# A change to a kernel

A Trainium2 kernel in raw Bass. Each change is traced through the code before it is run; then its result is given, and at the end why.

## The inputs

From the reference program:

~~~python
D_MODEL = 1024
BATCH = 1
SEQ = 512
DEPTH = 1
CHUNK = 64
QBLK = 128
N_HEADS_A = 4
HEAD_DIM_A = 64
V_DIM_A = 2 * HEAD_DIM_A
ATTN_WIDTH = N_HEADS_A * V_DIM_A
CONV_WIDTH = D_MODEL // 2
CONV_K = 31
N_REL_BUCKETS = 32
REL_MAX_DIST = 128
N_GROUPS = 8
EXPERTS_PER_GROUP = 8
N_EXPERTS = N_GROUPS * EXPERTS_PER_GROUP
TOP_K = 2
D_EXPERT = D_MODEL // 2
MOE_BLK = 128
EPS = 1e-6
Q_COLS = N_HEADS_A * 2 * HEAD_DIM_A
K_COLS = N_HEADS_A * 2 * HEAD_DIM_A
V_COLS = ATTN_WIDTH
GLU_COLS = 2 * CONV_WIDTH
GATE_COLS = 2 * D_MODEL
IN_COLS = Q_COLS + K_COLS + V_COLS + GLU_COLS + GATE_COLS
kernel_name = "hybrid_diffattn_conformer_hmoe_block"
_drawn_inputs = setup_inputs
def setup_inputs(seed: int = 0) -> dict:
    key = jax.random.key(seed)
    ks = jax.random.split(key, 26)
    def nrm(k, shape, scale):
        return jax.random.normal(k, shape, jnp.float32) * scale
    L, D = DEPTH, D_MODEL
    return {
        "x": nrm(ks[0], (BATCH, SEQ, D), 1.0),
        "w_in": nrm(ks[1], (L, D, IN_COLS), D ** -0.5),
        "lambda_q1": nrm(ks[2], (L, HEAD_DIM_A), 0.1),
        "lambda_k1": nrm(ks[3], (L, HEAD_DIM_A), 0.1),
        "lambda_q2": nrm(ks[4], (L, HEAD_DIM_A), 0.1),
        "lambda_k2": nrm(ks[5], (L, HEAD_DIM_A), 0.1),
        "g_subln": 1.0 + nrm(ks[6], (L, V_DIM_A), 0.02),
        "rel_bias": nrm(ks[7], (N_REL_BUCKETS, N_HEADS_A), 0.2),
        "w_attn_up": nrm(ks[8], (L, ATTN_WIDTH, D), ATTN_WIDTH ** -0.5),
        "w_dw": nrm(ks[9], (L, CONV_K, CONV_WIDTH), CONV_K ** -0.5),
        "b_dw": nrm(ks[10], (L, CONV_WIDTH), 0.02),
        "g_conv_ln": 1.0 + nrm(ks[11], (L, CONV_WIDTH), 0.02),
        "b_conv_ln": nrm(ks[12], (L, CONV_WIDTH), 0.02),
        "w_conv_pw2": nrm(ks[13], (L, CONV_WIDTH, D), CONV_WIDTH ** -0.5),
        "b_conv_pw2": nrm(ks[14], (L, D), 0.02),
        "w_out": nrm(ks[15], (L, D, D), D ** -0.5),
        "g_mix": 1.0 + nrm(ks[16], (L, D), 0.02),
        "g_ffn": 1.0 + nrm(ks[17], (L, D), 0.02),
        "w_router_group": nrm(ks[18], (L, D, N_GROUPS), D ** -0.5),
        "b_router_group": nrm(ks[19], (L, N_GROUPS), 0.01),
        "w_router_expert": nrm(ks[20], (L, D, N_EXPERTS), D ** -0.5),
        "b_router_expert": nrm(ks[21], (L, N_EXPERTS), 0.01),
        "w_exp_gate": nrm(ks[22], (L, N_EXPERTS, D, D_EXPERT), D ** -0.5),
        "w_exp_up": nrm(ks[23], (L, N_EXPERTS, D, D_EXPERT), D ** -0.5),
        "w_exp_down": nrm(ks[24], (L, N_EXPERTS, D_EXPERT, D), D_EXPERT ** -0.5),
        "g_final": 1.0 + nrm(ks[25], (D,), 0.02),
    }
def setup_inputs(seed=0):
    import zlib
    import numpy as np
    out = dict(_drawn_inputs(seed))
    spreads = {}
    factors = {'g_subln': 10.534,
     'g_conv_ln': 13.082,
     'b_conv_ln': 13.62,
     'b_conv_pw2': 10.194,
     'b_router_group': 25.118,
     'b_router_expert': 30.363,
     'g_final': 7.924,
     'lambda_k2': 2.728,
     'g_ffn': 5.582}
    for name, (base, spread) in spreads.items():
        noise = np.random.default_rng([zlib.crc32(name.encode()), seed]).standard_normal(out[name].shape)
        drawn = base * np.exp(spread * noise) if base else spread * noise
        out[name] = __import__('jax').numpy.asarray(drawn.astype(out[name].dtype))
    for name, factor in factors.items():
        out[name] = (out[name] * factor).astype(out[name].dtype)
    return out
~~~

## The kernel

This version passes the check below. Parts that the changes do not touch are left out, as marked.

~~~python
import math
from contextlib import ExitStack
import numpy as np
import concourse.bass as bass
from concourse import mybir
F32 = mybir.dt.float32
I32 = mybir.dt.int32
U32 = mybir.dt.uint32
F32R = mybir.dt.float32r
ALU = mybir.AluOpType
ACT = mybir.ActivationFunctionType
X = mybir.AxisListType.X
P = 128
SEQ, D = 512, 1024
T = SEQ // P
KD = D // P
# ... lines 17 to 19 left out
KC = CW // P
# ... lines 21 to 23 left out
GROUPS, EPG = 8, 8
NE = GROUPS * EPG
DE = 512
BLK = 32
NG = P // BLK
NBUF = 3
LEAD = NBUF
STATIC = 4096.0
MAXPOS = 162
# ... lines 33 to 35 left out
QCOLS = D // NG
# ... lines 37 to 53 left out
for _n, _w in [("ident", P), ("ones", P), ("pos", BLK), ("slot", 1), ("bucket", 5 * P), ("before", P), ("block", MAXPOS),
               ("flip", P), ("lane8", EPG), ("mask", P), ("turn", MAXPOS), ("class_before", NE), ("class_of", NBUF),
               ("class", 1), ("base", 1), ("expert", 1), ("blocks_min", 1), ("movable", 1), ("tie_row", NE), ("tie", 1),
               ("opposite", 1), ("pos_static", BLK)]:
# ... lines 58 to 73 left out
def constants():
# ... lines 75 to 82 left out
    put("before", p < np.arange(P)[None])
    put("ones", np.ones((P, P)))
    put("pos", np.tile(np.arange(BLK), (P, 1)))
    put("slot", p % BLK - BLK * LEAD)
# ... lines 87 to 105 left out
    put("expert", (number % GROUPS * EPG + number // GROUPS)[:, None])
    put("pos_static", np.tile(STATIC + np.arange(BLK), (P, 1)))
    put("lane8", np.tile(np.arange(EPG), (P, 1)))
# ... lines 109 to 140 left out
AT = {key: n for n, key in enumerate(PLAN)}
CHUNKS = ["glu_b", "glu_a", "q", "k", "v", "g0", "g1", "g2", "g3", "pw2", "up", "o0"]
# ... lines 143 to 145 left out
PLACE = {"glu_b": 0, "glu_a": 1, "q": 0, "k": 1, "v": 0, "g0": 1, "g1": 0, "g2": 1, "g3": 0,
# ... lines 147 to 157 left out
def conv_groups():
    done, groups = [0] * KC, []
    def take(n, upto):
        group = []
        for _ in range(n):
            c = min(range(upto), key=lambda i: done[i])
            group.append((done[c], c))
            done[c] += 1
# ... lines 166 to 171 left out
CONV_AT = {op: n for n, op in enumerate(op for group in CONV for op in group)}
def block_kernel(nc, a, out):
    def ap(name):
        return a[name]
    bias_dram = nc.dram_tensor("bias_rows", [HEADS, 5 * P], F32, kind="Internal").ap()
    with ExitStack() as ctx:
# ... lines 178 to 185 left out
        def sem(name):
            return ctx.enter_context(nc.semaphore(name))
# ... lines 188 to 201 left out
        weights = sb("weights", [P, 6 * NBUF, 4, DE])
# ... lines 203 to 217 left out
        router_w = sb("router_w", [P, (KD + 1) * (GROUPS + NE)])
        w_r = router_w[:, 0:KD * (GROUPS + NE)].rearrange("p (c n) -> p c n", c=KD)
        b_r = router_w[:, KD * (GROUPS + NE):]
        vec = sb("vec", [P, NVEC])
        taps = sb("taps", [P, KC, TAPS])
        def const(name, rows=P):
            at, w = CONST[name]
            return consts[0:rows, at:at + w]
# ... lines 226 to 267 left out
        onehot2 = working(2 * T * BLK).rearrange("p (t k s) -> p t k s", t=T, k=2)
        onehots = [working(T * BLK).rearrange("p (t s) -> p t s", t=T) for _ in range(NBUF)]
        rows_sb = working(QCOLS)
        hTb = working(QCOLS)
        gsig, act, actT = working(P), working(P), working(P)
        y_sb = [working(QCOLS) for _ in range(NBUF)]
        w_rows = [router_w[:, 0:SEQ], g_ffn[:, 0:SEQ], g_ffn[:, SEQ:2 * SEQ]]
        g_fin = weights[:, 0, 0:2, :].rearrange("p a n -> p (a n)")
# ... lines 276 to 290 left out
        def late_temp(*shape, rows=P):
            return split_view(working(math.prod(shape))[0:rows], shape)
        NR = GROUPS + NE
        logits = split_view(g_ffn[:, 0:T * NR], (T, NR))
        sel = late_temp(T, GROUPS, EPG)
        hot_e = [split_view(onehot2.rearrange("p t k s -> p (t k s)"), (T, NE)), split_view(w_rows[2][:, 0:T * NE], (T, NE))]
        hot_sum = split_view(y_sb[1], (T, NE))
        hot_c = split_view(w_rows[2][:, T * NE:2 * T * NE], (T, NE))
        own, first_b = late_temp(MAXPOS, rows=NE), late_temp(P, rows=NE)
        row_key, cmp, perm, perm_t = (late_temp(NE, rows=NE) for _ in range(4))
        order_cmp, load_hot, nblk_b = (late_temp(NE, rows=NE) for _ in range(3))
        ps_all = ps("all", [P, 8, 512])
        pair_a, ps_s, pair_b, pair_c = (ps_all[:, 2 * n:2 * n + 2, :] for n in range(4))
        bank = [pair_a[:, 0, :], pair_a[:, 1, :], pair_b[:, 0, :]]
        ps_t, ps_o, ps_oT = pair_b[:, 1, :], pair_c[:, 0, :], pair_c[:, 1, :]
        e1_inverse = ps_s[:, 0, 0:1]
        ln_rstd = ps_oT
        conv_sum = [ps_s[:, 0, :], ps_s[:, 1, :], ps_t[:, :], ps_o[:, :]]
# ... lines 309 to 314 stand in the diff
        LAST = (2, 3, 0, 1)
        pairs = [pair_a, ps_s, pair_b, pair_c]
        def rows_of(t):
            return pairs[t].rearrange("p a n -> p (a n)")
        hx_bank = [ps_t, ps_o, ps_oT, ps_s[:, 0, :], ps_s[:, 1, :], bank[2], ps_t, ps_o]
        def xT_bank(n):
            return (pair_a, pair_b)[n // 2 % 2][:, n % 2, :]
# ... lines 322 to 325 left out
        in_x = [sem(f"in_x{t}") for t in range(T)]
# ... lines 327 to 357 left out
        hot_ready, count_done, rank_done = sem("hot_ready"), sem("count_done"), sem("rank_done")
        ranks_in, ranked = sem("ranks_in"), sem("ranked")
        nblk_ready, turns_done = sem("nblk_ready"), sem("turns_done")
        first_ready, first_done = sem("first_ready"), sem("first_done")
        tables_in, tables_done = sem("tables_in"), sem("tables_done")
        xT_done, xT_ready = sem("xT_done"), sem("xT_ready")
        d_spread, d_done, w_spread, w_done, list_ready = (sem("d_spread"), sem("d_done"), sem("w_spread"), sem("w_done"),
# ... lines 365 to 370 stand in the diff
        hTb_done, hTb_ready = sem("hTb_done"), sem("hTb_ready")
        gsig_ready, act_ready = sem("gsig_ready"), sem("act_ready")
        actT_done, actT_ready = sem("actT_done"), sem("actT_ready")
        y_ready = sem("y_ready")
        listed, place_free = sem("listed"), sem("place_free")
        loop_v = sem("loop_v")
        in_gfin = sem("in_gfin")
        step_done, z_ready, z_sq, z_rms, fin_ready, out_done = sem("step_done"), sem("z_ready"), sem("z_sq"), sem("z_rms"), sem("fin_ready"), sem("out_done")
        col = [0]
        def cols(n):
# ... lines 381 to 383 left out
        ssq, rms, rstd = cols(T), cols(T), cols(T)
        lam_dot, lam_e, neg_lam, gsub = cols(2), cols(2), cols(1), cols(1)
        nmax, esum, eratio = cols(4), cols(2 * HEADS * T), cols(2)
        osq, orms, orstd, esum_rec = cols(HEADS * T), cols(HEADS * T), cols(HEADS * T), cols(HEADS * T)
        ssq2, rms2, rstd2 = cols(T), cols(T), cols(T)
        ssq3, rms3, rstd3 = cols(T), cols(T), cols(T)
        wts = cols(2 * T)
        dest = cols(2 * T)
        def small_temp(*shape, rows=P):
            return split_view(cols(math.prod(shape))[0:rows], shape)
        static_at = small_temp(T, NBUF)
        g_e, hot_g, hot_1, hot_2, le = (small_temp(T, EPG) for _ in range(5))
        gbest, code, m1, m2, d_e, gden, eden = (small_temp(T) for _ in range(7))
        ekey, rank_e, eblk, expert_r, blocks, used = (small_temp(1, rows=NE) for _ in range(6))
        unused, first_pos, turn_lo, turn_hi, rounds, own_turns = (small_temp(1, rows=NE) for _ in range(6))
        load_no, load_next, free_after = (small_temp(1, rows=NE) for _ in range(3))
        own_hot, ecmp = small_temp(NBUF, rows=NE), small_temp(SEQ // BLK, rows=NE)
        first_of, rank_of, steps_of, pos_of, slot_of = (small_temp(2 * T) for _ in range(5))
        steps = hot_c.rearrange("p t e -> p (t e)")[:, 0:2 * T * (SEQ // BLK)].rearrange("p (j n) -> p j n", j=2 * T)
        tables = consts[0:1, BUCKET:BUCKET + NTABLE].bitcast(I32)
        loads_at = tables[:, 0:MAXPOS]
# ... lines 405 to 418 left out
        def static_expert(n):
            return slice(NE - 1 - n, NE - n)
        def expert_of(n):
            o = NE - 1 - n
            return o % GROUPS * EPG + o // GROUPS
# ... lines 424 to 428 left out
        def chunk_ready(eng, name):
            before = [c for c in CHUNKS[:CHUNKS.index(name)] if PLACE[c] == PLACE[name]]
            eng.wait_ge(in_ring[PLACE[name]], 16 * (len(before) + 1))
        def tile_ready(eng, kind, m):
            eng.wait_ge(tile_done, AT[kind, m] + 1)
        def copied(kind, m):
            return bank_out[AT[kind, m] % NBANK]
        def tile_out(eng, kind, m):
            eng.wait_ge(copied(kind, m), AT[kind, m] // NBANK + 1)
        def bank_of(kind, m):
            return bank[AT[kind, m] % NBANK]
        STEPS = HEADS * T
# ... lines 441 to 447 stand in the diff
                src = {"g_mix": "g_mix", "b_pw2": "b_conv_pw2", "b_dw": "b_dw", "g_ln": "g_conv_ln",
                       "b_ln": "b_conv_ln", "g_sub": "g_subln"}[name]
# ... lines 450 to 457 stand in the diff
                if name == "up":
                    tile_ready(sp, *PIECE_TILE[-1])
                elif before:
                    tile_ready(sp, *LAST_TILE[before[-1]])
                if name in ("up", "pw2"):
                    src = ap("w_attn_up" if name == "up" else "w_conv_pw2")[0].rearrange("(c p) n -> p c n", p=P)
                    sp.dma_start(chunk(name), src).then_inc(in_ring[PLACE[name]], 16)
                else:
                    sp.dma_start(chunk(name), chunk_src[name]).then_inc(in_ring[PLACE[name]], 16)
                if name == "glu_b":
                    sp.dma_start(consts[:, P:], ap("consts")[:, P:]).then_inc(in_const2, 16)
                    for j, lam in enumerate(("lambda_q1", "lambda_k1", "lambda_q2", "lambda_k2")):
                        sp.dma_start(lam_in[:, j, :], ap(lam)[0].partition_broadcast(P)).then_inc(in_bcast, 16)
                if name == "q":
                    sp.dma_start(g_ffn[:, :], ap("g_ffn")[0].partition_broadcast(P)).then_inc(in_router, 16)
                    sp.dma_start(b_r[:, 0:GROUPS], ap("b_router_group")[0].partition_broadcast(P)).then_inc(in_router, 16)
                    sp.dma_start(b_r[:, GROUPS:], ap("b_router_expert")[0].partition_broadcast(P)).then_inc(in_router, 16)
                    sp.dma_start(w_r[:, :, 0:GROUPS],
                                 ap("w_router_group")[0].rearrange("(p c) n -> p c n", c=KD)).then_inc(in_router, 16)
                    sp.dma_start(w_r[:, :, GROUPS:],
# ... lines 478 to 481 left out
            def load_third(base, i, e):
                at = slice(base + 2 * i, base + 2 * i + 2) if isinstance(base, int) else bass.ds(base + 2 * i, 2)
                dst = weights[:, at, :, :]
                if i < 2:
                    sp.dma_start(dst.rearrange("p a c n -> p (a c n)"),
                                 (wg, wu)[i][e].rearrange("e p n -> (e p) n")).then_inc(in_w[i], 16)
                else:
                    sp.dma_start(dst.rearrange("p a c n -> p a (c n)"),
                                 wd[e].rearrange("e p h n -> (e p) h n")).then_inc(in_w[i], 16)
            def load_first(n, i):
                if n:
                    sp.wait_ge(in_w[i], 16 * n)
                load_third(6 * n, i, slice(expert_of(n), expert_of(n) + 1))
# ... lines 495 to 497 left out
            for t in range(T):
                sp.dma_start(x[:, t, :], ap("x")[0, t * P:(t + 1) * P, :]).then_inc(in_x[t], 16)
            load_first(0, 1)
            tile_ready(sp, *LAST_TILE["up"])
            load_first(0, 2)
            tile_ready(sp, "out", 2 * T - 1)
            load_first(0, 0)
            load_first(1, 1)
# ... lines 506 to 514 stand in the diff
                base = sp.value_load(base_at[0:1, bass.ds(n, 1)], min_val=0, max_val=6 * (NBUF - 1))
                free = sp.value_load(free_at[0:1, bass.ds(n, 1)], min_val=1, max_val=MAXPOS)
                return bass.ds(e, 1), base, free
            def load_gate_up(n, e, base, free):
                sp.wait_ge(in_w[0], 16 * n)
                sp.wait_ge(gu_done, free)
                sp.sem_inc(place_free, 1)
                load_third(base, 0, e)
                sp.wait_ge(in_w[1], 16 * n)
                load_third(base, 1, e)
            def load_down(n, e, base, free):
                sp.wait_ge(down_done, free)
                sp.wait_ge(in_w[2], 16 * n)
                load_third(base, 2, e)
            n_loads = sp.value_load(loads_i, min_val=NBUF + 1, max_val=NE)
# ... lines 530 to 533 left out
            last = sp.value_load(last_round, min_val=2, max_val=ROUNDS - 1)
            sp.wait_ge(gu_done, NBUF * last + 1)
            sp.dma_start(g_fin, ap("g_final").partition_broadcast(P)).then_inc(in_gfin, 16)
            for n, t in enumerate(LAST):
# ... lines 538 to 541 left out
        def _(pool):
# ... lines 543 to 555 left out
            for n in range(len(PIECES)):
# ... lines 557 to 560 left out
                if n == 3:
                    pool.wait_ge(bias_out, 16)
                    for h in range(HEADS):
                        row = bias_dram[h, 0:SEQ]
                        pool.dma_start(strip[:, h, :],
                                       bass.AP(tensor=row.tensor, offset=row.offset, ap=[[1, P], [1, SEQ]]))\
# ... lines 567 to 570 left out
            def wide_part(name, j, high, n, low):
                pool.wait_ge(high, n)
                at = slice(j * P, (j + 1) * P)
# ... lines 574 to 596 left out
        def _(act_e):
            n_link = [0]
            def link(ins):
                n_link[0] += 1
                ins.then_inc(link_s, 1)
                act_e.wait_ge(link_s, n_link[0])
# ... lines 603 to 606 left out
            for t in range(T):
                if t % 2 == 0:
                    act_e.wait_ge(in_x[t + 1], 16)
# ... lines 610 to 637 left out
            for n, (name, m) in enumerate(GLU):
# ... lines 639 to 675 left out
            def keep_o(s):
                act_e.wait_ge(o_done, s + 1)
                act_e.activation(o_raw[:, s, :], ps_o[:, 0:P], ACT.Copy).then_inc(o_copied, 1)
                if s >= 2:
                    act_e.wait_ge(o_sq, s - 1)
                act_e.activation(osq_junk[:, s % 2, :], ps_o[:, 0:P], ACT.Square,
                                 scale=VD ** -0.5, accum_out=osq[:, s:s + 1]).then_inc(o_sq, 1)
            def silu(c):
                act_e.wait_ge(ln_ready, c + 1)
                act_e.activation(conv[:, c, :], conv[:, c, :], ACT.Silu,
# ... lines 686 to 719 left out
            def wide_high_part(name, j, high):
                chunk_ready(act_e, name)
                at = slice(j * P, (j + 1) * P)
# ... lines 723 to 781 left out
            act_e.activation(g_e, g_e, ACT.Exp).then_inc(g_exp, 1)
            act_e.wait_ge(e_exp_in, 1)
            act_e.activation(d_e, d_e, ACT.Exp).then_inc(e_exp, 1)
            def copy_rows(p):
                act_e.wait_ge(rows_done, p + 1)
                act_e.activation(rows_sb, ps_rows[:, 0:QCOLS], ACT.Copy).then_inc(rows_ready, 1)
            def rows_to_block(p):
# ... lines 789 to 796 stand in the diff
                act_e.activation(actT, ps_actT[:, 0:P], ACT.Copy).then_inc(actT_ready, 1)
                if more:
                    rows_to_block(p + 1)
                else:
                    act_e.activation(rms3[:, 0:1], eps_col, ACT.Sqrt, bias=eps_col).then_inc(table_set, 1)
                act_e.wait_ge(down_done, p + 1)
                act_e.activation(y_sb[c], ps_y[:, 0:QCOLS], ACT.Copy).then_inc(y_ready, 1)
            copy_rows(0)
            rows_to_block(0)
            position(0, 0)
            position(1, 1)
            for done, banks, rows in ((d_done, ps_d, d_list), (w_done, ps_w, w_list)):
                for k in range(2):
                    act_e.wait_ge(done, k + 1)
                    act_e.activation(rows[:, k, :], banks[:, k, :], ACT.Copy).then_inc(list_ready, 1)
            position(2, 2)
            act_e.wait_ge(listed, 1)
            last = act_e.value_load(last_round, min_val=2, max_val=ROUNDS - 1)
            with act_e.Fori(1, last) as r:
                for c in range(NBUF):
                    position(NBUF * r + c, c)
            for c in range(NBUF):
                position(NBUF * last + c, c, more=c < NBUF - 1)
# ... lines 820 to 822 left out
            for n, t in enumerate(LAST):
# ... lines 824 to 829 left out
        def _(dve):
            n_link = [0]
            def link(ins):
                n_link[0] += 1
                ins.then_inc(link_v, 1)
                dve.wait_ge(link_v, n_link[0])
            dve.memset(small[:, 511:512], EPS).then_inc(eps_set, 1)
            def square_x(t):
                dve.wait_ge(in_x[t], 16)
# ... lines 839 to 899 left out
            def add_bias(s):
# ... lines 901 to 903 left out
                link(dve.tensor_tensor(
                    ps_s[:, :, 0:n], ps_s[:, :, 0:n],
                    strip[:, h, SEQ - n:SEQ].unsqueeze(1).to_broadcast([P, 2, n]), ALU.add))
# ... lines 907 to 988 left out
            for t in range(T):
                dve.wait_ge(in_x[t], 32)
# ... lines 991 to 1004 left out
            NR = GROUPS + NE
            dve.wait_ge(logits_done, 1)
            lg = ps_s[:, 0, 0:T * NR].rearrange("p (t n) -> p t n", n=NR)
            link(dve.tensor_tensor(logits, lg, b_r.unsqueeze(1).to_broadcast([P, T, NR]), ALU.add))
            def over(v, n):
                return v.unsqueeze(2).to_broadcast([P, v.shape[1], n])
            def first_max(values, best, code, hot):
                link(dve.tensor_reduce(best, values, X, ALU.max))
                link(dve.tensor_tensor(hot, values, over(best, EPG), ALU.is_equal))
                link(dve.scalar_tensor_tensor(out=hot, in0=hot, scalar=-float(EPG), in1=lane8, op0=ALU.mult, op1=ALU.add))
                link(dve.tensor_reduce(code, hot, X, ALU.min))
                link(dve.tensor_tensor(hot, hot, over(code, EPG), ALU.is_equal))
            lane8 = const("lane8").unsqueeze(1).to_broadcast([P, T, EPG])
            first_max(logits[:, :, 0:GROUPS], gbest, code, hot_g)
            dve.tensor_tensor(g_e, logits[:, :, 0:GROUPS], over(gbest, EPG), ALU.subtract).then_inc(g_exp_in, 1)
            group_hot = hot_g.unsqueeze(3).to_broadcast([P, T, GROUPS, EPG])
            link(dve.tensor_tensor(sel, logits[:, :, GROUPS:].rearrange("p t (g j) -> p t g j", g=GROUPS), group_hot,
                                   ALU.mult))
            link(dve.tensor_reduce(le, sel.rearrange("p t g j -> p t j g"), X, ALU.add))
            first_max(le, m1, code, hot_1)
# ... lines 1025 to 1034 stand in the diff
            numbers, ones_e = const("block", NE), const("ones", NE)
            def static_places():
                at = slice(NE - NBUF, NE)
                link(dve.scalar_tensor_tensor(out=static_at, in0=hot_sum[:, :, at], scalar=STATIC, in1=ranks[:, :, at],
                                              op0=ALU.mult, op1=ALU.add))
            def static_onehot(p):
                pos = const("pos_static").unsqueeze(1).to_broadcast([P, T, BLK])
                dve.tensor_tensor(onehots[p], over(static_at[:, :, NBUF - 1 - p], BLK), pos,
                                  ALU.is_equal).then_inc(hot_b, 1)
            def rank_experts():
# ... lines 1045 to 1050 left out
                link(dve.tensor_scalar(ecmp, numbers[:, 0:SEQ // BLK], float(BLK), ps_t[0:NE, 0:1], ALU.mult, ALU.is_lt))
# ... lines 1052 to 1081 left out
            def take_loads():
# ... lines 1083 to 1085 left out
                link(dve.tensor_scalar(loads_at, ps_loads[0:1, 0:MAXPOS], 1.0, None, ALU.max))
                dve.engine_nop().then_inc(listed, 1)
            def place_rows():
                for k in range(2):
                    link(dve.tensor_tensor(hot_c, hot_e[k], ranks, ALU.mult))
                    link(dve.tensor_reduce(rank_of.rearrange("p (t k) -> p t k", k=2)[:, :, k], hot_c, X, ALU.add))
                    link(dve.tensor_tensor(hot_c, hot_e[k],
                                           ps_tables[:, 64:64 + NE].unsqueeze(1).to_broadcast([P, T, NE]), ALU.mult))
                    link(dve.tensor_reduce(first_of.rearrange("p (t k) -> p t k", k=2)[:, :, k], hot_c, X, ALU.add))
                link(dve.tensor_scalar(slot_of, rank_of, 1.0 / BLK, None, ALU.mult))
                link(dve.tensor_tensor(steps, over(slot_of, SEQ // BLK),
                                       const("block")[:, 0:SEQ // BLK].unsqueeze(1).to_broadcast([P, 2 * T, SEQ // BLK]),
# ... lines 1098 to 1102 left out
                link(dve.scalar_tensor_tensor(out=slot_of, in0=steps_of, scalar=-float(BLK), in1=rank_of,
                                              op0=ALU.mult, op1=ALU.add))
                link(dve.scalar_tensor_tensor(out=dest, in0=pos_of, scalar=float(BLK), in1=slot_of,
                                              op0=ALU.mult, op1=ALU.add))
                dve.tensor_scalar(dest, dest, -float(BLK * LEAD), None, ALU.add).then_inc(loop_v, 1)
# ... lines 1108 to 1116 left out
            def spread(rows, values, made):
                for k in range(2):
                    one = values.rearrange("p (t k) -> p t k", k=2)[:, :, k]
                    dve.tensor_tensor(rows[:, k, :].rearrange("p (t s) -> p t s", t=T), over(one, P),
                                      ident.unsqueeze(1).to_broadcast([P, T, P]), ALU.mult).then_inc(made, 1)
            hot_k = onehot2.rearrange("p t k s -> p (t k) s")
            def next_onehot(c, p):
                dve.wait_ge(loop_v, 2 * p + 1)
                dve.wait_ge(hot_b, p + LEAD - 1)
                dve.tensor_tensor(hot_k, over(dest, BLK), pos8, ALU.is_equal).then_inc(loop_v, 1)
                dve.wait_ge(loop_v, 2 * p + 2)
                dve.tensor_tensor(onehots[c], onehot2[:, :, 0, :], onehot2[:, :, 1, :], ALU.add).then_inc(hot_b, 1)
                dve.tensor_scalar(dest, dest, -float(BLK), None, ALU.add).then_inc(loop_v, 1)
            def weigh_slots(p, c):
                dve.wait_ge(loop_w, 3 * p + 1)
                dve.wait_ge(w_ready, p + 1)
# ... lines 1133 to 1137 left out
                dve.tensor_tensor(w_rows[c], w_rows[c], ps_second, ALU.add).then_inc(w_ready, 1)
                dve.tensor_scalar(slot_at, slot_at, float(BLK), None, ALU.add).then_inc(loop_w, 1)
            def add_half(number, half, banks):
                dve.wait_ge(sums_done, number)
                for g in range(NG):
                    rows = add_rows(2 * g + half)
                    ins = dve.tensor_tensor(rows, rows, banks[g].rearrange("p (t s) -> p t s", t=T), ALU.add)
                ins.then_inc(sums_added, 1)
            def gate_and_up(p):
                dve.wait_ge(gsig_ready, p + 1)
                dve.tensor_tensor(act, gsig, ps_gu[:, P:2 * P], ALU.mult).then_inc(act_ready, 1)
            dve.wait_ge(rank_done, 1)
# ... lines 1150 to 1164 left out
            dve.sem_inc(loop_v, 2)
# ... lines 1166 to 1171 left out
            dve.sem_inc(loop_w, 1)
            dve.sem_inc(w_ready, 1)
# ... lines 1174 to 1176 left out
            dve.sem_inc(sums_added, 2)
            def add_sums(r):
                add_half(2 * r, 0, ps_add)
                add_half(2 * r + 1, 1, ps_add)
            last = dve.value_load(last_round, min_val=2, max_val=ROUNDS - 1)
            with dve.Fori(1, last) as r:
                for c in range(NBUF):
                    p = NBUF * r + c
                    gate_and_up(p)
                    next_onehot((c + 2) % NBUF, p)
# ... lines 1187 to 1199 stand in the diff
                link(dve.reciprocal(rstd3[:, t:t + 1], rms3[:, t:t + 1]))
                dve.scalar_tensor_tensor(out=x[:, t, :], in0=rows_of(t), scalar=rstd3[:, t:t + 1], in1=g_fin,
                                         op0=ALU.mult, op1=ALU.mult).then_inc(fin_ready, 1)
            dve.wait_ge(in_gfin, 16)
            for n, t in enumerate(LAST):
                final_norm(n, t)
        @block.tensor
        def _(pe):
# ... lines 1208 to 1213 left out
            def split_columns(kind, m, n):
# ... lines 1215 to 1224 left out
                for i, (w, rows) in enumerate(passes):
                    if n == 0 and i == 1:
                        pe.wait_ge(w_split, 1)
                    for c in range(KD):
# ... lines 1229 to 1232 left out
                        last = mm(dst[:, :], w[:, c, :], rows[:, c, :],
# ... lines 1234 to 1263 left out
            for n, (name, m) in enumerate(GLU):
# ... lines 1265 to 1273 left out
            for t in range(T):
                dst = open_tile("v", t)
                for i, (rows, w) in enumerate([(hT, w_high["v"]), (hT, w_low["v"]), (hT_low, w_high["v"])]):
                    for c in range(KD):
                        last = mm(dst[:, :], rows[:, c, t * P:(t + 1) * P], w[:, c, :],
# ... lines 1279 to 1300 left out
            def products(s):
# ... lines 1302 to 1305 left out
                for j in range(i + 1):
                    tile_out(pe, "v", j)
                    last = mm(ps_o[:, 0:P], aT[:, s % 2, j * P:(j + 1) * P],
                              v_sb[:, j, h * VD:(h + 1) * VD], start=j == 0, stop=j == i)
                last.then_inc(o_done, 1)
            for s in range(STEPS + 1):
# ... lines 1312 to 1316 left out
                if s == 5:
                    dst = open_tile("mean", 0)
                    for c in range(KC):
                        last = mm(dst[:, :], const("ones"), conv[:, c, :], start=c == 0, stop=c == KC - 1)
                    last.then_inc(tile_done, 1)
                if s == 8:
                    dst = open_tile("var", 0)
                    for c in range(KC):
                        pe.wait_ge(sq_ready, c + 1)
                        last = mm(dst[:, :], const("ones"), sq2[:, c % 2, :], start=c == 0, stop=c == KC - 1)
# ... lines 1327 to 1344 left out
            def split_wide(kind, m, name, j, rows_high, rows_low, high, low, n, low_rows, n_rows):
                dst = open_tile(kind, m)
                at = slice(j * P, (j + 1) * P)
# ... lines 1348 to 1365 left out
            NR = GROUPS + NE
# ... lines 1367 to 1381 left out
            def out_tile(t, half):
                dst = open_tile("out", 2 * t + half)
                rows = slice(t * P, (t + 1) * P)
                pe.wait_ge(out_w_high, 4 * half + 4)
                for c in range(KD):
                    if t + half == 0:
                        pe.wait_ge(m_high, c + 1)
                    mm(dst[:, :], gates_r[:, KD + c, rows], out_high(half, c)[:, 0, :], start=c == 0, stop=False)
                pe.wait_ge(out_w_low, 4 * half + 4)
                for c in range(KD):
                    mm(dst[:, :], gates_r[:, KD + c, rows], out_low(half)[:, c, :], start=False, stop=False)
                for c in range(KD):
                    if t + half == 0:
                        tile_out(pe, "ya", c)
                    last = mm(dst[:, :], gates_r[:, c, rows], out_high(half, c)[:, 0, :], start=False, stop=c == KD - 1)
# ... lines 1397 to 1408 left out
            ones, before = const("ones"), const("before")
            for n in range(2 * T):
                if n >= 4:
                    pe.wait_ge(xT_ready, n - 3)
                for c in range(4):
                    at = (n % 2 * 4 + c) * P
                    last = pe.transpose(xT_bank(n)[:, c * P:(c + 1) * P], x[:, n // 2, at:at + P], ident)
                last.then_inc(xT_done, 1)
            for _ in range(KEEP_BUSY):
# ... lines 1418 to 1433 stand in the diff
                    for g in range(NG):
                        last = mm(ps_rows[g * BLK:(g + 1) * BLK, 0:QCOLS], onehots[c][:, t, :],
                                  h2[:, t, g * QCOLS:(g + 1) * QCOLS], start=t == 0, stop=t == T - 1)
                last.then_inc(rows_done, 1)
            def transpose_rows(p):
                pe.wait_ge(rows_ready, p + 1)
                for c in range(2):
                    last = pe.transpose(ps_hTb[:, c * P:(c + 1) * P], rows_sb[:, c * P:(c + 1) * P], ident)
                last.then_inc(hTb_done, 1)
            def gate_up(p, c, loads):
                pe.wait_ge(hTb_ready, p + 1)
                pe.wait_ge(in_w[0], 16 * loads)
                pe.wait_ge(in_w[1], 16 * loads)
                for r in range(KD):
                    rows = hTb[:, r % 2 * P + r // 2 * BLK:r % 2 * P + (r // 2 + 1) * BLK]
                    at = 6 * c + r // 4
                    for g in range(NG):
                        cols = slice(g // 2 * 256 + g % 2, g // 2 * 256 + 256, 2)
                        last = mm(ps_gu[g * BLK:(g + 1) * BLK, 0:2 * P].rearrange("p (a n) -> p a n", a=2),
                                  rows, weights[:, at:at + 3:2, r % 4, cols], start=r == 0, stop=r == KD - 1)
                last.then_inc(gu_done, 1)
            def transpose_act(p):
                pe.wait_ge(act_ready, p + 1)
                pe.transpose(ps_actT[:, 0:P], act, ident).then_inc(actT_done, 1)
            def down(p, c, loads):
                pe.wait_ge(actT_ready, p + 1)
                pe.wait_ge(in_w[2], 16 * loads)
                for k in range(NG):
                    for g in range(NG):
                        last = mm(ps_y[g * BLK:(g + 1) * BLK, 0:QCOLS], actT[:, k * BLK:(k + 1) * BLK],
                                  weights[:, 6 * c + 4 + k // 2, k % 2 * 2 + g // 2, g % 2 * QCOLS:(g % 2 + 1) * QCOLS],
                                  start=k == 0, stop=k == NG - 1)
                last.then_inc(down_done, 1)
            def rank_rows():
# ... lines 1468 to 1470 left out
                mm(ps_tables[0:NE, 128:128 + NE], ones[0:NE, 0:NE], cmp, start=True, stop=True).then_inc(ranked, 1)
# ... lines 1472 to 1480 left out
            def load_rows():
                pe.wait_ge(tables_in, 1)
                for n, column in enumerate((expert_r, const("base", NE), free_after)):
                    mm(ps_tables[0:1, 256 + n * NE:256 + (n + 1) * NE], column, load_hot, start=True, stop=True)
                mm(ps_tables[0:1, 256 + 3 * NE:257 + 3 * NE], rounds, ident[0:NE, 0:1], start=True, stop=True)
                mm(ps_tables[0:1, 257 + 3 * NE:258 + 3 * NE], used, ones[0:NE, 0:1], start=True, stop=True)
                mm(ps_loads[0:1, 0:MAXPOS], load_next, own, start=True, stop=True).then_inc(tables_done, 1)
            def spread_rows():
                for spread, done, banks, rows in ((d_spread, d_done, ps_d, d_list), (w_spread, w_done, ps_w, w_list)):
                    for k in range(2):
                        pe.wait_ge(spread, k + 1)
                        mm(banks[:, k, :], ones, rows[:, k, :], start=True, stop=True).then_inc(done, 1)
            def sum_experts(half, banks):
                for j in range(NBUF):
                    for g in range(NG):
                        rows = slice(g * BLK, (g + 1) * BLK)
                        last = mm(banks[g], y_sb[j][rows, half * P:(half + 1) * P], w_rows[j][rows, :],
                                  start=j == 0, stop=j == NBUF - 1)
                last.then_inc(sums_done, 1)
            def sum_round(n, half, banks):
                if half == 0:
                    pe.wait_ge(y_ready, NBUF * n)
                    pe.wait_ge(w_ready, NBUF * n + 1)
                pe.wait_ge(sums_added, 2 * n + half)
                pe.sem_inc(sums_begun, 1)
                sum_experts(half, banks)
            def lead(p):
                gate_up(p, p, p + 1)
                if p == 0:
                    turns_of_classes()
                gather(p + 1, (p + 1) % NBUF)
                if p == 0:
# ... lines 1513 to 1521 stand in the diff
            rank_rows()
            transpose_rows(0)
            for p in range(LEAD):
                lead(p)
# ... lines 1526 to 1545 stand in the diff
                    position(r, c)
            def turn_back(t, halves):
                for half in halves:
                    for c in range(4 * half, 4 * half + 4):
                        mm(pairs[t][:, half, c % 4 * P:(c % 4 + 1) * P], x[:, t, c * P:(c + 1) * P], ident,
                           start=c % 4 == 0, stop=False, is_transpose=True)
            def add_rows_of(c, places, stop=False):
                for t, g in places:
                    rows = slice(g * BLK, (g + 1) * BLK)
                    done = mm(pairs[t][:, g // 2, g % 2 * QCOLS:(g % 2 + 1) * QCOLS], w_rows[c][rows, t * P:(t + 1) * P],
                              y_sb[c][rows, :], start=False, stop=stop)
                return done
# ... lines 1558 to 1590 stand in the diff
_INS = ["x", "w_in", "lambda_q1", "lambda_k1", "lambda_q2", "lambda_k2", "g_subln", "rel_bias", "w_attn_up", "w_dw",
        "b_dw", "g_conv_ln", "b_conv_ln", "w_conv_pw2", "b_conv_pw2", "w_out", "g_mix", "g_ffn", "w_router_group",
        "b_router_group", "w_router_expert", "b_router_expert", "w_exp_gate", "w_exp_up", "w_exp_down", "g_final"]
def kernel(**inputs):
    import concourse.bacc as bacc
    from concourse.bass_utils import run_bass_kernel_spmd
    nc = bacc.Bacc("TRN2", target_bir_lowering=False, num_devices=1)
    arrays, a = {}, {}
# ... lines 1599 to 1608 left out
~~~

## The check

Each version is built for the chip and then run in the instruction-level simulator with its race detector on. The run must end, and the outputs must be finite and agree with the reference within bounds. A version can fail by a data race, a semaphore race, a deadlock, NaN or inf, wrong values, a read of memory that it has not written, or a refusal by the build. The simulator fills memory that was never written with NaN and refuses most reads of bytes that still belong to an earlier tile.

## Change 1, to the kernel above

~~~diff
--- before.py
+++ after.py
@@ -309,6 +309,7 @@
         ps_gu, ps_actT = bank[0], bank[0][:, 2 * P:]
         ps_rows, ps_hTb = bank[1], bank[1][:, QCOLS:]
         ps_y, ps_second = ps_s[:, 0, :], ps_s[:, 1, :]
+        ps_gate = ps_y[:, QCOLS:QCOLS + P]
         ps_d, ps_w = pair_b, pair_c
         ps_tables, ps_ranks, ps_loads = ps_oT, ps_o, ps_t[:, 2 * P:]
         ps_add = [bank[2], ps_t, ps_o, ps_oT]
@@ -365,6 +366,7 @@
                                                           sem("list_ready"))
         w_ready, loop_w = sem("w_ready"), sem("loop_w")
         sums_begun, sums_done, sums_added = sem("sums_begun"), sem("sums_done"), sem("sums_added")
+        gate_done = sem("gate_done")
         in_w = [sem(f"in_w{i}") for i in range(3)]
         gu_done, down_done = sem("gu_done"), sem("down_done")
         hot_b, rows_done, rows_ready = sem("hot_b"), sem("rows_done"), sem("rows_ready")
@@ -441,7 +443,7 @@
         block = ctx.enter_context(nc.Block())
         @block.sync
         def _(sp):
-            for t in range(2):
+            for t in range(T):
                 sp.dma_start(x[:, t, :], ap("x")[0, t * P:(t + 1) * P, :]).then_inc(in_x[t], 16)
             at = 0
             for name, rows in VEC_ROWS:
@@ -450,8 +452,6 @@
                 sp.dma_start(rows29[at:at + rows, :], ap(src)[0].rearrange("(r p) -> r p", p=P)).then_inc(in_small, 16)
                 at += rows
             sp.dma_start(taps_row, ap("w_dw")[0]).then_inc(in_small, 16)
-            for t in range(2, T):
-                sp.dma_start(x[:, t, :], ap("x")[0, t * P:(t + 1) * P, :]).then_inc(in_x[t], 16)
             sp.dma_start(rb_sb[:, :], ap("rel_bias")).then_inc(in_rb, 16)
             for n, name in enumerate(CHUNKS):
                 before = [c for c in CHUNKS[:n] if PLACE[c] == PLACE[name]]
@@ -506,9 +506,9 @@
             load_first(1, 2)
             load_first(1, 0)
             load_first(2, 1)
-            load_first(2, 2)
             sp.wait_ge(logits_done, 1)
             load_first(2, 0)
+            load_first(2, 2)
             sp.wait_ge(listed, 1)
             def load_values(n):
                 e = sp.value_load(expert_at[0:1, bass.ds(n, 1)], min_val=0, max_val=NE - 1)
@@ -789,8 +789,8 @@
                 act_e.wait_ge(hTb_done, p + 1)
                 act_e.activation(hTb, ps_hTb[:, 0:QCOLS], ACT.Copy).then_inc(hTb_ready, 1)
             def position(p, c, more=True):
-                act_e.wait_ge(gu_done, p + 1)
-                act_e.activation(gsig, ps_gu[:, 0:P], ACT.Silu).then_inc(gsig_ready, 1)
+                act_e.wait_ge(gu_done if more else gate_done, p + 1 if more else 1)
+                act_e.activation(gsig, ps_gu[:, 0:P] if more else ps_gate, ACT.Silu).then_inc(gsig_ready, 1)
                 if more:
                     copy_rows(p + 1)
                 act_e.wait_ge(actT_done, p + 1)
@@ -1025,10 +1025,13 @@
             link(dve.scalar_tensor_tensor(out=le, in0=hot_1, scalar=NEG, in1=le, op0=ALU.mult, op1=ALU.add))
             first_max(le, m2, code, hot_2)
             dve.tensor_tensor(d_e, m2, m1, ALU.subtract).then_inc(e_exp_in, 1)
-            for k, hot in enumerate((hot_1, hot_2)):
-                link(dve.tensor_tensor(hot_e[k].rearrange("p t (j g) -> p t g j", g=GROUPS), group_hot,
-                                       hot.unsqueeze(2).to_broadcast([P, T, GROUPS, EPG]), ALU.mult))
-            dve.tensor_tensor(hot_sum, hot_e[0], hot_e[1], ALU.add).then_inc(hot_ready, 1)
+            def by_expert(experts, hot):
+                return dve.tensor_tensor(experts.rearrange("p t (j g) -> p t g j", g=GROUPS), group_hot,
+                                         hot.unsqueeze(2).to_broadcast([P, T, GROUPS, EPG]), ALU.mult)
+            link(dve.tensor_tensor(le, hot_1, hot_2, ALU.add))
+            by_expert(hot_sum, le).then_inc(hot_ready, 1)
+            for experts, hot in zip(hot_e, (hot_1, hot_2)):
+                link(by_expert(experts, hot))
             pos8 = const("pos").unsqueeze(1).to_broadcast([P, 2 * T, BLK])
             pos4 = const("pos").unsqueeze(1).to_broadcast([P, T, BLK])
             ranks = ps_ranks[:, 0:T * NE].rearrange("p (t e) -> p t e", t=T)
@@ -1187,13 +1190,15 @@
                     if c == 0:
                         add_sums(r)
                     weigh_slots(p, c)
+            add_half(2 * last, 0, ps_add)
             gate_and_up(NBUF * last)
             next_onehot(2, NBUF * last)
-            add_sums(last)
+            add_half(2 * last + 1, 1, ps_add)
             weigh_slots(NBUF * last, 0)
             gate_and_up(NBUF * last + 1)
             weigh_slots(NBUF * last + 1, 1)
             weigh_slots(NBUF * last + 2, 2)
+            dve.wait_ge(gu_done, NBUF * last + 3)
             gate_and_up(NBUF * last + 2)
             def final_norm(n, t):
                 dve.wait_ge(z_rms, n + 1)
@@ -1418,16 +1423,16 @@
                 mm(ps_s[:, 1, 0:2 * P], ident, consts[:, 0:2 * P], start=True, stop=True)
             pe.wait_ge(hot_ready, 1)
             pe.wait_ge(xT_ready, 2 * T)
+            mm(ps_o[:, 0:T * NE], before, hot_sum.rearrange("p t e -> p (t e)"), start=True, stop=False)
+            for u in range(T - 1):
+                last = mm(ps_o[:, (u + 1) * NE:T * NE].rearrange("p (t e) -> p t e", e=NE), ones,
+                          hot_sum[:, u:u + 1, :].to_broadcast([P, T - 1 - u, NE]), start=False, stop=u == T - 2)
+            last.then_inc(rank_done, 1)
             for t in range(T):
                 last = mm(ps_t[0:NE, 0:1], hot_sum[:, t, :], ones[:, 0:1], start=t == 0, stop=t == T - 1)
             for t in range(T):
                 last = mm(ps_t[0:NE, NE:2 * NE], ones[:, 0:NE], hot_sum[:, t, :], start=t == 0, stop=t == T - 1)
             last.then_inc(count_done, 1)
-            mm(ps_o[:, 0:T * NE], before, hot_sum.rearrange("p t e -> p (t e)"), start=True, stop=False)
-            for u in range(T - 1):
-                last = mm(ps_o[:, (u + 1) * NE:T * NE].rearrange("p (t e) -> p t e", e=NE), ones,
-                          hot_sum[:, u:u + 1, :].to_broadcast([P, T - 1 - u, NE]), start=False, stop=u == T - 2)
-            last.then_inc(rank_done, 1)
             def gather(p, c):
                 pe.wait_ge(hot_b, p + 1)
                 for t in range(T):
@@ -1513,9 +1518,9 @@
                     first_rows()
                 transpose_act(p)
                 transpose_rows(p + 1)
+                down(p, p, p + 1)
                 if p == 0:
                     load_rows()
-                down(p, p, p + 1)
                 if p == 1:
                     spread_rows()
             gather(0, 0)
@@ -1526,20 +1531,46 @@
             pe.wait_ge(listed, 1)
             pe.wait_ge(list_ready, 4)
             pe.sem_inc(sums_done, 1)
-            def position(r, c, more=True):
+            def position(r, c):
                 p = NBUF * r + c
                 loads = pe.value_load(loads_at[0:1, bass.ds(p, 1)], min_val=1, max_val=NE)
                 gate_up(p, c, loads)
                 if c == 0:
                     sum_round(r, 0, ps_add)
-                if more:
-                    gather(p + 1, (c + 1) % NBUF)
+                gather(p + 1, (c + 1) % NBUF)
                 transpose_act(p)
-                if more:
-                    transpose_rows(p + 1)
+                transpose_rows(p + 1)
                 if c == 0:
                     sum_round(r, 1, ps_add)
                 down(p, c, loads)
+            def first_of_last(p):
+                loads = pe.value_load(loads_at[0:1, bass.ds(p, 1)], min_val=1, max_val=NE)
+                gate_up(p, 0, loads)
+                sum_round(last, 1, ps_add)
+                gather(p + 1, 1)
+                transpose_act(p)
+                transpose_rows(p + 1)
+                down(p, 0, loads)
+            def position_of_last(p):
+                loads = pe.value_load(loads_at[0:1, bass.ds(p, 1)], min_val=1, max_val=NE)
+                gate_up(p, 1, loads)
+                gather(p + 1, 2)
+                transpose_act(p)
+                transpose_rows(p + 1)
+                down(p, 1, loads)
+            def end_of_last(p):
+                loads = pe.value_load(loads_at[0:1, bass.ds(p, 1)], min_val=1, max_val=NE)
+                for a in range(2):
+                    pe.wait_ge(in_w[a], 16 * loads)
+                    for r in range(KD):
+                        rows = hTb[:, r % 2 * P + r // 2 * BLK:r % 2 * P + (r // 2 + 1) * BLK]
+                        for g in range(NG):
+                            cols = slice(g // 2 * 256 + g % 2, g // 2 * 256 + 256, 2)
+                            done = mm((ps_gate, ps_gu[:, P:2 * P])[a][g * BLK:(g + 1) * BLK, :], rows,
+                                      weights[:, 12 + r // 4 + 2 * a, r % 4, cols], start=r == 0, stop=r == KD - 1)
+                    done.then_inc((gate_done, gu_done)[a], 1)
+                transpose_act(p)
+                down(p, 2, loads)
             last = pe.value_load(last_round, min_val=2, max_val=ROUNDS - 1)
             with pe.Fori(1, last) as r:
                 for c in range(NBUF):
@@ -1558,33 +1589,42 @@
             STEP_1 = [(2, 0), (3, 1), (2, 2), (3, 3), (0, 2), (1, 3)]
             STEP_2 = [(2, 1), (3, 0), (2, 3), (3, 2), (0, 3), (1, 2)]
             LEFT_1, LEFT_2 = [(0, 0), (1, 1)], [(0, 1), (1, 0)]
-            position(last, 0)
-            position(last, 1)
+            sum_round(last, 0, ps_add)
+            first_of_last(NBUF * last)
             pe.wait_ge(sums_added, 2 * last + 2)
+            pe.sem_inc(sums_begun, 1)
+            for t in (2, 3):
+                turn_back(t, (0, 1))
+            pe.wait_ge(w_ready, NBUF * last + 2)
+            pe.wait_ge(y_ready, NBUF * last + 1)
+            add_rows_of(0, STEP_1[:4]).then_inc(step_done, 1)
+            pe.wait_ge(step_done, 1)
+            add_rows_of(0, STEP_2[:4]).then_inc(step_done, 1)
+            position_of_last(NBUF * last + 1)
             pe.wait_ge(hTb_ready, NBUF * last + 3)
             pe.wait_ge(w_ready, NBUF * last + 4)
+            for t in (0, 1):
+                turn_back(t, (1,))
             pe.wait_ge(y_ready, NBUF * last + 2)
+            pe.wait_ge(step_done, 2)
             pe.sem_inc(sums_begun, 1)
-            for t in range(T):
-                turn_back(t, (0, 1) if t >= 2 else (1,))
-            for c in range(2):
-                done = add_rows_of(c, STEP_1)
-            done.then_inc(step_done, 1)
-            pe.wait_ge(step_done, 1)
-            for c in range(2):
-                add_rows_of(c, STEP_2)
-            position(last, 2, more=False)
+            add_rows_of(0, STEP_1[4:])
+            add_rows_of(1, STEP_1).then_inc(step_done, 1)
+            pe.wait_ge(step_done, 3)
+            add_rows_of(0, STEP_2[4:])
+            add_rows_of(1, STEP_2)
+            end_of_last(NBUF * last + 2)
             turn_back(0, (0,))
             pe.wait_ge(y_ready, NBUF * last + 3)
             pe.sem_inc(sums_begun, 1)
             add_rows_of(2, STEP_2).then_inc(step_done, 1)
-            pe.wait_ge(step_done, 2)
+            pe.wait_ge(step_done, 4)
             add_rows_of(2, STEP_1, stop=True).then_inc(z_ready, 1)
             turn_back(1, (0,))
             for c in range(NBUF):
                 done = add_rows_of(c, LEFT_1)
             done.then_inc(step_done, 1)
-            pe.wait_ge(step_done, 3)
+            pe.wait_ge(step_done, 5)
             for c in range(NBUF):
                 done = add_rows_of(c, LEFT_2, stop=c == NBUF - 1)
             done.then_inc(z_ready, 1)
~~~

### Trace

1. The hunks in order.
- H1: new `ps_gate = ps_y[:, QCOLS:QCOLS + P]`, columns 256:384 of bank 2.
- H2: new semaphore `gate_done`.
- H3, H4: all four `x` loads are issued first, each on its own `in_x[t]`.
- H5: `load_first(2, 2)` moves behind `logits_done` and `load_first(2, 0)`.
- H6: ScalarE's last Silu waits on `gate_done` and reads `ps_gate`.
- H7: `hot_sum` is formed from `le = hot_1 + hot_2`; `hot_ready` fires before `hot_e` is written.
- H8: VectorE splits `add_sums(last)` and adds a `gu_done` wait.
- H9: rank matmuls (`ps_o`) precede count matmuls (`ps_t`).
- H10: `load_rows()` follows `down(0)`.
- H11: new `first_of_last`, `position_of_last`, `end_of_last`.
- H12: the PE tail is reordered over `pairs`, `step_done`, `sums_begun`.

2. Bank map, with `ps_all` indices. `pair_a` = 0,1, `ps_s` = 2,3, `pair_b` = 4,5, `pair_c` = 6,7. `ps_gu` and `ps_actT` are in 0, `ps_rows` and `ps_hTb` in 1, `ps_y` and `ps_gate` in 2, `ps_second` in 3, `ps_add` in 4 to 7. `pairs[t][:, h]` is bank 2t+h. Take last = 2, so the final positions are p = 6, 7, 8.

3. H3 to H5. The `x` loads keep their semaphores and counts. `load_first(2, 2)` keeps `in_w[2] >= 32` and only starts later. `logits_done` precedes `down(2)` on PE, so no cycle forms. The weights wait of `down(2, 2, 3)` remains 48.

4. H7. `link` orders the write of `le` before `by_expert(hot_sum, le)`. Earlier readers of `le` in `first_max` are all linked. The value is `group_hot*(hot_1+hot_2)`, equal to the old sum. PE reads only `hot_sum` under `hot_ready`, and `hot_e` is read in `place_rows` on VectorE after its links. The `d_e` instruction reads `m2` and `m1`, which are untouched. This is sound.

5. H9. `rank_done` now fires before the count matmuls write bank 5. Does VectorE read `ps_t[0:NE, 0:1]` on `rank_done` alone? `count_done` still rides on the last count matmul. The wait for it in `rank_experts` (lines 1045 to 1050) is left out. The reads of `ranks` in bank 6 follow `rank_done` and do not share a bank with the counts.

6. H10. `load_rows` writes banks 7 and 5 under `tables_in`, and `down(0)` writes bank 2. The `tables_in` wait now comes later on PE, and `down(0)` needs only `actT_ready >= 1` and `in_w[2] >= 16`. The VectorE order in lines 1150 to 1164 is left out. If `gate_and_up(1)` follows `take_loads`, `load_rows` still precedes `gate_up(1)`. No cycle is visible.

7. Sum counts. `sums_done` starts at 1 and round r adds two, so it stands at 2r−1 before round r. `add_half(2r)` needs half 0 and `add_half(2r+1)` needs half 1. `sums_added` starts at 2.
- After round 1: `sums_done` 3, `sums_added` 4.
- `sum_round(2, 0)` waits `y_ready >= 6`, `w_ready >= 7`, `sums_added >= 4`. ScalarE gives `y_ready` 6 after `down(5)`, already issued. `sums_done` becomes 4.
- VectorE's `add_half(4)` raises `sums_added` to 5 without needing `gate_up(6)`.
- `sum_round(2, 1)` waits for 5, and `sums_done` becomes 5.
- `add_half(5)` follows `gate_and_up(6)` and `next_onehot(2, 6)`, neither needing later PE work, and gives 6.
- PE waits `2*last+2` = 6 before `turn_back(2)` and `turn_back(3)` write banks 4 to 7, so VectorE's reads there are finished.
The counts agree and no deadlock arises.

8. `add_rows_of(0, …[:4])`. `STEP_1[:4]` and `STEP_2[:4]` cover all eight (t, g) with t in 2, 3. `y_ready >= 7` is the copy of position 6 into `y_sb[0]`. `w_ready >= 8` is needed for `w_rows[0]`. In the passing code 10 covers position 8, so the value p+2 covers position p, and 8 covers position 6. `weigh_slots(6, 0)` precedes `gate_and_up(7)` on VectorE, so it does not need `gate_up(7)`. Its middle lines 1133 to 1137 are left out.

9. Row tiles. The Trainium skill, page "PSUM — Partial Sum Buffer", states that different row tiles must not write one bank at once. `STEP_1[:4]` uses banks 4, 6, 5, 7 and `STEP_2[:4]` uses 4, 6, 5, 7 with the other row groups. `step_done >= 1` separates them. `step_done >= 2` precedes `add_rows_of(1, STEP_1)`. `STEP_1[4:]` uses bank 1 with g=2 and bank 3 with g=3, the same rows as `STEP_1` for c=1. `step_done >= 3` precedes the `STEP_2` group. The later `add_rows_of(2, STEP_2)` repeats the same groups. Increments run 1 to 5, each waited in turn. Every place receives c = 0, 1, 2 once.

10. `turn_back(t, (1,))` for t = 0, 1 writes banks 1 and 3. `hTb_ready >= 9` closes ScalarE's last bank 1 read, and `w_ready >= 10` closes VectorE's last `ps_second` read. That wait needs `weigh_slots(8, 2)`, which stands before the new `gu_done >= 9` wait. No cycle.

11. `ps_gate`, bank 2. ScalarE's previous read there is the copy of position 7, and `y_ready >= 8` precedes `end_of_last`. `hTb_ready >= 9` replaces the wait of `gate_up`. `start=r == 0` per quadrant g opens the group. The weight index `12 + r//4 + 2*a` equals `at:at+3:2` for c = 2, and `cols` holds 128 elements. The Silu read follows `gate_done`, while PE writes bank 0 for a = 1. `down(8)` rewrites bank 2 after `actT_ready >= 9`, which ScalarE raises after the chain `gsig_ready`, `act_ready`, `actT_done`. This is ordered.

12. Bank 0 at a = 1. Earlier readers are VectorE's `gate_and_up(7)`, closed by `act_ready >= 8` in `transpose_act(7)`, and ScalarE's `actT` copy, closed by `actT_ready >= 8` in `down(7)`. VectorE reads the up half after `gu_done >= 9`, incremented by a = 1, and after `gsig_ready >= 9`. `turn_back(0, (0,))` follows `actT_ready >= 9`. `turn_back(1, (0,))` in bank 2 follows `y_ready >= 9`.

13. `sums_begun`. Old tail: two increments from round 2, then two more. New tail: two from round 2, then three, an extra one after `sums_added >= 6`. Who waits on it? No printed line does; a waiter, if there is one, lies in omitted lines. The first new increment comes on PE after `sums_added >= 6`, at the same count as the old third increment, but before the `w_ready >= 10` wait. The increments within rounds keep their numbering. Each is a sequencer increment following semaphore waits. Whether a waiter could be met by a different increment cannot be decided from the printed lines.

14. Overwrites of sum operands. `y_sb[0]` of position 6 is written after `down_done >= 7`; `down(6)` is issued after `sum_round(2, 1)`. The Trainium skill, page "TensorE: Matmul & The Clock Gate", states that matmuls finish in program order. `w_rows[0]` is rewritten after `add_half(5)`, that is after `sums_done >= 5`. `g_fin` lands in `weights[:, 0]` after `gu_done >= 7`, unchanged, and `end_of_last` reads slots 12 to 15 only.

15. Weighing. No fault follows from the printed lines. The open points are an unseen waiter of `sums_begun` and the unseen `count_done` wait, both only possible. The riskiest new access is the matmul group into `ps_gate` in the bank of `ps_y`, closed by `pe.wait_ge(y_ready, NBUF * last + 2)`. The forecast is a pass.

Verdict before the run: it passes the check (chance of passing: 72 in 100).

### Result

The version passed the check.

## Why change 1 passed

A near version failed with a data race:

~~~text
PsumBankConflict: PSUM bank conflict (core 0): Activation READ(ps_all) and the earlier PE WRITE(ps_all) both use PSUM bank 0, partitions 0-31, and nothing orders them: the earlier instruction is PE instruction #6959 and engine Activation is only synchronized with PE instructions through #6950.
Prior Instruction I-5098 :  PE Matmult out=[dt.float32@ps_all_set+128:[[4096, 32], [1, 128]]] in=[dt.float32@sb_weights_set+29696:[[36864, 128], [2, 128]], dt.float32@sb_late_set+928:[[3700, 128], [1, 32]]] start_tensor_calc=False stop_tensor_calc=False tile_size=(128, 32) tile_position=(0, 0) 
[cut]
~~~

From that version to this one:

~~~diff
--- before.py
+++ after.py
@@ -310,4 +310,5 @@
         ps_rows, ps_hTb = bank[1], bank[1][:, QCOLS:]
         ps_y, ps_second = ps_s[:, 0, :], ps_s[:, 1, :]
+        ps_gate = ps_y[:, QCOLS:QCOLS + P]
         ps_d, ps_w = pair_b, pair_c
         ps_tables, ps_ranks, ps_loads = ps_oT, ps_o, ps_t[:, 2 * P:]
@@ -789,9 +790,6 @@
                 act_e.activation(hTb, ps_hTb[:, 0:QCOLS], ACT.Copy).then_inc(hTb_ready, 1)
             def position(p, c, more=True):
-                if more:
-                    act_e.wait_ge(gu_done, p + 1)
-                else:
-                    act_e.wait_ge(gate_done, 1)
-                act_e.activation(gsig, ps_gu[:, 0:P], ACT.Silu).then_inc(gsig_ready, 1)
+                act_e.wait_ge(gu_done if more else gate_done, p + 1 if more else 1)
+                act_e.activation(gsig, ps_gu[:, 0:P] if more else ps_gate, ACT.Silu).then_inc(gsig_ready, 1)
                 if more:
                     copy_rows(p + 1)
@@ -1569,5 +1567,5 @@
                         for g in range(NG):
                             cols = slice(g // 2 * 256 + g % 2, g // 2 * 256 + 256, 2)
-                            done = mm(ps_gu[g * BLK:(g + 1) * BLK, a * P:(a + 1) * P], rows,
+                            done = mm((ps_gate, ps_gu[:, P:2 * P])[a][g * BLK:(g + 1) * BLK, :], rows,
                                       weights[:, 12 + r // 4 + 2 * a, r % 4, cols], start=r == 0, stop=r == KD - 1)
                     done.then_inc((gate_done, gu_done)[a], 1)
~~~

The change lets ScalarE start the last Silu on `gate_done`, after only the gate half of `end_of_last`, while TensorE goes on with the up half. The Trainium skill, page "PSUM — Partial Sum Buffer", states the rule: two engines on one bank × quadrant at once collide, even on disjoint columns.

The near version wrote both halves into `ps_gu[..., a * P:(a + 1) * P]` and read `ps_gu[:, 0:P]` after `gate_done`. The message names an Activation read and a PE write in bank 0, partitions 0-31. The write `ps_all_set+128`, 128 columns wide, is the a = 1 half; the read is that Silu. The weights offset 29696 is slot 14 at `r % 4` = 2 and g = 0, the ninth matmul of a = 1, so the write #6959 lies nine past #6950, and ScalarE was synchronized only through the last matmul of a = 0, which carries `gate_done`. In the original kernel `gu_done` rode on the last matmul of both halves, which protected the same read.

The passing version sends a = 0 to `ps_gate = ps_y[:, QCOLS:QCOLS + P]`, bank 2, so the Silu reads bank 2 while a = 1 writes bank 0. Bank 2 is free because `pe.wait_ge(y_ready, NBUF * last + 2)` precedes `end_of_last`, and the following `down` waits on `actT_ready`, which follows the Silu through `gsig_ready`, `act_ready` and `actT_done`. `dve.wait_ge(gu_done, NBUF * last + 3)` orders VectorE's bank 0 read. A chip run was not run.

The trace in hindsight. Step 11 decided it: the Silu reads bank 2 while PE writes bank 0 for a = 1; step 12 closed VectorE's read. Step 15 ranked the write into `ps_gate` above that overlap, which is where the near version broke. Step 13's "old third increment" counts within the tail and is right there. Step 14 is false in "`end_of_last` reads slots 12 to 15 only": its call `down(p, 2, loads)` also reads slots 16 and 17, though none of these is slot 0, where `g_fin` lands. Steps 5, 6, 8 and 13 rested on left-out lines; step 8 inferred p+2 from the old constant. The pass settles the `count_done` and `sums_begun` doubts for the simulator.

To carry over. When a matmul group is split so that another engine reads the first part on an earlier semaphore, check that the remaining matmuls write a different PSUM bank or quadrant or wait for that read, and that a new bank's earlier readers and later writers are ordered.
